# A change to a kernel

A Trainium2 kernel in raw Bass. Each change is traced through the code before it is run; then its result is given, and at the end why.

## The inputs

From the reference program:

~~~python
D_MODEL = 1024
BATCH = 1
SEQ = 256
DEPTH = 2
HEAD_DIM = 64
ROPE_THETA = 500000.0
ROPE_DIM = HEAD_DIM // 4
NORM_EPS = 1e-6
Q_BLOCK = 128
NEG = -1e30
D_FF = 4 * D_MODEL
A_HEADS = 4
A_NOPE = HEAD_DIM - ROPE_DIM
A_VDIM = HEAD_DIM
A_KV_RANK = 128
IDX_HEADS = 4
IDX_DIM = 32
IDX_ROPE = IDX_DIM // 4
DSA_TOPK = 256
B_WIDTH = 256
S5_GROUP = 16
S5_GROUPS = B_WIDTH // S5_GROUP
S5_STATE = 64
S5_DT_MIN = 1e-3
S5_DT_MAX = 1e-1
C_HEADS = 8
C_KV_HEADS = 2
C_GROUP = C_HEADS // C_KV_HEADS
CMP_BLOCK = 32
CMP_STRIDE = 16
SEL_BLOCK = 64
SEL_TOPN = 16
SEL_FORCE = 1e9
WINDOW = 512
D_MIX = A_HEADS * A_VDIM + B_WIDTH + C_HEADS * HEAD_DIM
IN_SIZES = (
    A_HEADS * HEAD_DIM,
    A_KV_RANK,
    ROPE_DIM,
    IDX_HEADS * IDX_DIM,
    IDX_DIM,
    IDX_HEADS,
    B_WIDTH,
    C_HEADS * HEAD_DIM,
    6 * C_KV_HEADS * HEAD_DIM,
    3 * C_HEADS,
)
N_IN = sum(IN_SIZES)
kernel_name = "hybrid_dsa_s5_nsa_parallel_heads"
~~~

The reference program's inputs, by name, type and shape:

~~~text
x: float32 [1, 256, 1024]
positions: int32 [1, 256]
ln1_g: float32 [2, 1024]
w_in: float32 [2, 1024, 2124]
kv_norm_g: float32 [2, 128]
w_uk: float32 [2, 128, 4, 48]
w_uv: float32 [2, 128, 4, 64]
s5_lambda_re: float32 [2, 16, 64]
s5_lambda_im: float32 [2, 16, 64]
s5_log_step: float32 [2, 16]
s5_b_re: float32 [2, 16, 64, 16]
s5_b_im: float32 [2, 16, 64, 16]
s5_c_re: float32 [2, 16, 16, 64]
s5_c_im: float32 [2, 16, 16, 64]
s5_d: float32 [2, 16, 16]
s5_glu_w: float32 [2, 256, 256]
s5_glu_b: float32 [2, 256]
cmp_pos_k: float32 [2, 32, 64]
cmp_pos_v: float32 [2, 32, 64]
cmp_k_w1: float32 [2, 2048, 64]
cmp_k_w2: float32 [2, 64, 64]
cmp_v_w1: float32 [2, 2048, 64]
cmp_v_w2: float32 [2, 64, 64]
gain_a: float32 [2, 256]
gain_b: float32 [2, 256]
gain_c: float32 [2, 512]
w_out: float32 [2, 1024, 1024]
ln2_g: float32 [2, 1024]
w_up: float32 [2, 1024, 4096]
w_down: float32 [2, 4096, 1024]
final_g: float32 [1024]
~~~

## The kernel

This version passes the check below. Parts that the changes do not touch are left out, as marked.

~~~python
from contextlib import ExitStack
import numpy as np
import concourse.bass as bass
from concourse import mybir
F32 = mybir.dt.float32
F32R = mybir.dt.float32r
I32 = mybir.dt.int32
ALU = mybir.AluOpType
ACT = mybir.ActivationFunctionType
AX = mybir.AxisListType
PART = 128
D_MODEL = 1024
# ... lines 13 to 22 left out
A_HEADS, A_RANK, A_NOPE = 4, 128, HD - ROT
# ... lines 24 to 31 left out
C_HEADS, C_KV, C_GRP = 8, 2, 4
# ... lines 33 to 45 left out
O_VS = O_KS + C_KV * HD
O_KW = O_VS + C_KV * HD
O_VW = O_KW + C_KV * HD
# ... lines 49 to 77 left out
    def __init__(self, sem, per, seed=0):
        self.sem, self.per, self.seed, self.made = sem, per, seed, 0
    def by(self, ins, n=1):
        ins.then_inc(self.sem, n)
        self.made += n
        return ins
    def at(self, layer, k):
        return layer * self.per + (self.seed + k)
class Steps:
    def __init__(self, eng, sem):
        self.eng, self.sem, self.n = eng, sem, 0
# ... lines 89 to 95 left out
def trunk(nc, x_in, positions, ln1_g, w_in, kv_norm_g, w_uk, w_uv, s5_lambda_re, s5_lambda_im,
# ... lines 97 to 100 left out
    with ctx:
# ... lines 102 to 216 left out
        gate = sb("gate", [PART, TT, 3 * C_HEADS])
# ... lines 218 to 220 left out
        ex = tab_zone[:, 0:4 * 384].rearrange("p (b n) -> p b n", b=4)
        sc = sc_zone[:].rearrange("p (b n) -> p b n", b=4)
        pT = ptmp[:].rearrange("p b n -> p (b n)").rearrange("p (b n) -> p b n", b=4)
        pn = dtmp[:, 0:3].rearrange("p b n -> p (b n)").rearrange("p (b n) -> p b n", b=4)
        nmx = sb("nmx", [PART, 4, TT])
        sm = sb("sm", [PART, 4, TT])
        cf = sb("cf", [PART, 4, TT])
# ... lines 228 to 312 left out
        gate_sb = sig("gate_sb", 1)
        a_flag = sig("a_flag", 1)
        abias_sb = sig("abias_sb", 1)
        UNITS = C_HEADS + A_HEADS // 2
        s_ps = sig("s_ps", UNITS)
        s_sb = sig("s_sb", UNITS)
        e_sb = sig("e_sb", UNITS)
        cf_sb = sig("cf_sb", UNITS)
        pn_sb = sig("pn_sb", UNITS)
        pT_ps = sig("pT_ps", UNITS)
        pT_sb = sig("pT_sb", UNITS)
        pv_done = sig("pv_done", UNITS)
# ... lines 325 to 353 left out
        pairs = [("C", br, b) for br in range(2) for b in range(4)] + [("A", 0, b) for b in range(2)]
        C_PAIRS = C_HEADS
        HI_OUT = (None, 1, 3, 5)
        def load_b(eng, lyr, s):
            for i, bsrc in enumerate((s5_b_re, s5_b_im)):
                eng.dma_start(braw[:, i], bsrc[lyr].rearrange("(j g) p h -> (g p) j h", g=2)).then_inc(s.sem, 16)
        def load_c(eng, lyr):
            for i, csrc in enumerate((s5_c_re, s5_c_im)):
# ... lines 362 to 379 left out
        def load_params(eng, lyr, s, parts=("rows", "k", "v")):
# ... lines 381 to 387 left out
            for i, (a, b) in enumerate(((cmp_k_w1, cmp_k_w2), (cmp_v_w1, cmp_v_w2))):
# ... lines 389 to 409 left out
        def _(sp):
# ... lines 411 to 435 left out
            for L in range(DEPTH):
# ... lines 437 to 478 left out
                for c in range(1, CHUNKS):
                    up(c)
                    down(c - 1)
                    if L == DEPTH - 1 and c == 1:
                        sp.dma_start(fg, final_g.rearrange("(o d) -> o d", o=1).to_broadcast([PART, D_MODEL])).then_inc(fg_in.sem, 16)
# ... lines 484 to 491 left out
        def _(pool):
# ... lines 493 to 506 left out
            def ts(o, a, s1, s2, op0, op1=ALU.bypass):
                pool.nop(nofuse=True)
# ... lines 509 to 538 left out
            def prep_rest(occ):
# ... lines 540 to 554 left out
                zr = S(13).unsqueeze(2).to_broadcast([PART, PAIRS, 16])
                zi = S(15).unsqueeze(2).to_broadcast([PART, PAIRS, 16])
# ... lines 557 to 567 left out
            def prep_powers(occ):
# ... lines 569 to 576 left out
                for n in (1, 2, 4):
                    tt(pmag[:, :, n + 1:2 * n + 1], pmag[:, :, 1:n + 1],
                       pmag[:, :, n:n + 1].to_broadcast([PART, PAIRS, n]), ALU.mult, False)
# ... lines 580 to 584 left out
            def prep_near(occ):
                pool.wait_ge(prep_a.sem, prep_a.at(occ, 1))
                A = [pa[:, i, :, CQ:0:-1].unsqueeze(3).to_broadcast([PART, PAIRS, CQ, 16]) for i in range(2)]
                B = [bb[:, i].unsqueeze(2).to_broadcast([PART, PAIRS, CQ, 16]) for i in range(2)]
                prep_w.by(cmul(bp[:, :, 0], bp[:, :, 1], A[0], A[1], B[0], B[1], *W))
            def double(e, n, m):
                w = [e[:, i, :, n:n + 1].to_broadcast([PART, PAIRS, m]) for i in range(2)]
# ... lines 592 to 594 left out
            def prep_outputs(occ):
# ... lines 596 to 598 left out
                pool.memset(rot[:, 1, :, 0:1], 0.0)
                pool.tensor_copy(rot[:, 0, :, 1], pw[:, 0, :, CQ])
                step(pool.tensor_copy(rot[:, 1, :, 1], pw[:, 1, :, CQ]), False)
                step(pool.memset(dec[:, :, 0:1], 0.0), False)
                step(pool.tensor_copy(dec[:, :, 1:NC], pmag[:, :, CQ:CQ + 1].to_broadcast([PART, PAIRS, NC - 1])))
                for n in (1, 2, 4, 8):
                    step(double(rot, n, n))
                if occ == 0:
                    rstd(0, 2, rkv[:], stat[:, 2:4], A_RANK)
                prep_r.by(double(rot, 16, 15))
            def prep_far(occ):
                pool.wait_ge(ct_sb.sem, ct_sb.at(occ, 1))
                A = [pa[:, i, :, 0:CQ].unsqueeze(3).to_broadcast([PART, PAIRS, CQ, 16]) for i in range(2)]
                B = [ct[:, occ, i].unsqueeze(2).to_broadcast([PART, PAIRS, CQ, 16]) for i in range(2)]
                tt(ca[:, :, 0], A[0], B[0], ALU.mult, False)
                tt(W[0], A[1], B[1], ALU.mult, False)
                tt(ca[:, :, 1], A[0], B[1], ALU.mult, False)
                tt(W[1], A[1], B[0], ALU.mult)
                tt(ca[:, :, 0], ca[:, :, 0], W[0], ALU.add, False)
                prep_c.by(pool.tensor_tensor(ca[:, :, 1], ca[:, :, 1], W[1], ALU.subtract))
            def rstd(L, k, o, ss, n, scale=1.0):
                pool.wait_ge(sq_sum.sem, sq_sum.at(L, k))
                w = o.shape[1]
                mean = pst[:, 4 * (k - 1):4 * (k - 1) + w]
                ts(mean, ss, scale / n, EPS, ALU.mult, ALU.add)
                r_made.by(pool.tensor_tensor(o, mean, half_neg[:, 0:w], ALU.pow))
            def masks():
                pool.wait_ge(zeros.sem, 1)
                for a in (0, 256):
                    select(cmask[:, a:a + PART], [[-1, PART]], ALU.is_ge, NEG, 0, 1)
                select(mask8[:], [[-16, 8]], ALU.is_ge, 0.0, 0, 1)
                select(mask8[:], [[16, 8]], ALU.is_ge, 0.0, 15, -1)
                select(mhalf[:], [[-64, 2]], ALU.is_ge, 0.0, 0, 1)
                select(mhalf[:], [[64, 2]], ALU.is_ge, 0.0, 63, -1)
                select(mquart[:], [[-32, 4]], ALU.is_ge, 0.0, 0, 1)
                select(mquart[:], [[32, 4]], ALU.is_ge, 0.0, 31, -1)
                for t, fill in ((cadd, NEG), (cone, 0.0)):
                    select(t[:], [[PART, TT], [-CSTR, 16]], ALU.is_ge, fill, -(CMP - 1), 1)
                step(pool.memset(cadd[:, :, N_CMP:16], NEG))
                consts.by(pool.memset(cone[:, :, N_CMP:16], 0.0))
            masks()
            prep(0)
            prep_powers(0)
            prep_rest(0)
            load_params(pool, 0, cmp0, ("k", "v"))
            for L in range(DEPTH):
                if L:
                    pool.wait_ge(tile_sb.sem, tile_sb.at(L, 1))
                    input_rows(pool, L)
                    lags_out(pool, L)
                    lags_in(pool, L)
                if L == 0:
                    prep_outputs(0)
                if L:
                    rstd(L, 2, rkv[:], stat[:, 2:4], A_RANK)
                else:
                    pool.wait_ge(ct_ps.sem, ct_ps.at(L, 1))
                    load_c(pool, L + 1)
                def lo_out(n):
                    pool.wait_ge(lo_made.sem, lo_made.at(L, n))
                    pool.wait_ge(hi_made.sem, hi_made.at(L, n + 1))
                    lo_made.by(pool.tensor_tensor(w_lo[:, n % RING, :], raw[:, n % RING, :],
                                                  w_hi[:, n % RING, :].bitcast(F32), ALU.subtract))
                def keys_w():
                    pool.wait_ge(ks_roped.sem, ks_roped.at(L, 1))
                    pool.wait_ge(tile_sb.sem, tile_sb.at(L, 5))
                    kw = proj[:, :, O_KW:O_KW + C_KV * HD].rearrange("p t (h w) -> p t h w", w=HD)[:, :, :, 0:ROT]
                    c4, s4 = (t[:].unsqueeze(2).to_broadcast([PART, TT, C_KV, ROT]) for t in (rc, rs))
                    A, B = (dtmp[:, 3, a:a + 64].rearrange("p (t h m) -> p t h m", t=TT, h=C_KV) for a in (384, 448))
                    tt(A, kw, c4, ALU.mult, False)
                    tt(B[:, :, :, 0:HALF], kw[:, :, :, HALF:ROT], s4[:, :, :, 0:HALF], ALU.mult, False)
                    tt(B[:, :, :, HALF:ROT], kw[:, :, :, 0:HALF], s4[:, :, :, HALF:ROT], ALU.mult)
                    kw_roped.by(pool.tensor_tensor(kw, A, B, ALU.add))
                def gates():
                    pool.wait_ge(gate_in.sem, gate_in.at(L, 1))
                    ts(gate[:], gate[:], 0.5, 0.5, ALU.mult, ALU.add)
                    c_gate = gate[:].rearrange("p t (h n) -> p t h n", n=3)[:, :, :, 0]
                    gate_sb.by(pool.tensor_tensor(c_gate, c_gate, cone[:, :, 0:1].to_broadcast([PART, TT, C_HEADS]),
                                                  ALU.mult))
                keys_w()
# ... lines 679 to 693 stand in the diff
                    if p == 5:
                        pool.wait_ge(topped.sem, topped.at(L, 1))
                        pool.nop(nofuse=True)
                        a_flag.by(pool.tensor_scalar(abias, isc, -2e38, NEG, ALU.is_gt, ALU.mult))
                        pool.wait_ge(a_flag.sem, a_flag.at(L, 1))
                        select(abias[:, 0:PART], [[-1, PART]], ALU.is_ge, NEG, 0, 1)
                        abias_sb.by(pool.affine_select(out=abias[:, 256:384], in_=abias[:, 256:384], compare_op=ALU.is_ge,
                                                       fill=NEG, base=0, pattern=[[-1, PART]], channel_multiplier=1))
                def add_squares(o, i):
                    return pool.tensor_tensor(o_sq[:, o], o_sq[:, o], o_sq[:, i], ALU.add)
                pool.wait_ge(osq.sem, osq.at(L, 1))
                step(add_squares(2, 3), False)
                pool.wait_ge(osq.sem, osq.at(L, 3))
                step(add_squares(slice(4, 6), slice(6, 8)))
                o_added.by(add_squares(4, 5))
                pool.wait_ge(osq.sem, osq.at(L, 4))
                o_added.by(add_squares(0, 1))
                rstd(L, 3, rg[:], stat[:, 4:10], 1.0)
                rstd(L, 4, r2[:], stat[:, 10:12], D_MODEL)
                if L < DEPTH - 1:
                    pool.wait_ge(h_lo_made.sem, h_lo_made.at(L, 24))
                    pool.wait_ge(h_hi_made.sem, h_hi_made.at(L, 24))
                    load_b(pool, L + 1, first)
                    load_params(pool, L + 1, params)
                    prep(L + 1)
                    prep_powers(L + 1)
                    prep_rest(L + 1)
                    prep_near(L + 1)
                    prep_outputs(L + 1)
                    pool.wait_ge(prep_r.sem, prep_r.at(L + 1, 1))
                    prep_far(L + 1)
                if L < DEPTH - 1:
                    rstd(L + 1, 1, r1[:], stat[:, 0:2], D_MODEL)
            for t in range(TT):
                pool.wait_ge(tail_sq.sem, 2 * t + 2)
                mean = tail[:, 4 + t:5 + t]
                tt(mean, tail[:, 2 * t:2 * t + 1], tail[:, 2 * t + 1:2 * t + 2], ALU.add)
                ts(mean, mean, 1.0 / D_MODEL, EPS, ALU.mult, ALU.add)
                pool.tensor_tensor(r1[:, t:t + 1], mean, half_neg[:, 0:1], ALU.pow).then_inc(tail_r.sem, 1)
        @block.scalar
        def _(act):
            step = Steps(act, a_steps)
            def s5_exp(occ):
                step_s5.by(act.activation(sp[:, 0, :], lam[2][:, occ], ACT.Exp))
                act.wait_ge(lrs_s5.sem, lrs_s5.at(occ, 1))
                mag_s5.by(act.activation(sp[:, 1, :], sp[:, 21, :], ACT.Exp))
            def s5_trig(occ):
                act.wait_ge(den_s5.sem, den_s5.at(occ, 1))
                step(act.activation(sp[:, 8, :], sp[:, 2, :], ACT.Sin))
                trig_s5.by(act.activation(sp[:, 9, :], sp[:, 3, :], ACT.Sin))
            def h_parts(L, stage, gains, ks=range(KB)):
                for k in ks:
                    act.wait_ge(xT_ps.sem, xT_ps.at(L, (4 if stage == 2 else 0) + k // 2 + 1))
                    h_hi_made.by(act.activation(h_hi[:, k, :], xT_rows(k, stage),
                                                ACT.Copy, scale=gains[:, k:k + 1]))
            def hi(L, n):
                act.wait_ge(raw_in[n % RING].sem, raw_in[n % RING].at(L, landed(n)))
                act.wait_ge(used.sem, used.at(L, n + 1 - RING))
                hi_made.by(act.activation(w_hi[:, n % RING, 0:width(n)], raw[:, n % RING, 0:width(n)], ACT.Copy))
            def sums(L, c, s):
                for t in range(TT):
                    m = act.activation(projf[:, 0:D_MODEL], x[:, t, :], ACT.Square, accum_out=stat[:, c + t:c + t + 1])
                    if t < TT - 1:
                        step(m)
                s(m)
            for b in range(4):
                cols = slice(b * SEQ, (b + 1) * SEQ)
                act.dma_start(x[:, :, cols], x_in.rearrange("o (t p) d -> p (o t) d", p=PART)[:, :, cols])\
                    .then_inc(x_loaded[b].sem, 16)
            load_b(act, 0, first0)
            act.wait_ge(zeros.sem, 1)
            step(act.activation(sp[:, 23, :], half_neg[:], ACT.Exp))
            def vectors(i, src, a, b):
                act.wait_ge(vec_ps.sem, i)
                vec_sb.by(act.activation(vcol[:, :, a:b], src[:, 0:DEPTH * (b - a)].rearrange("p (l n) -> p l n", l=DEPTH),
                                         ACT.Copy))
            vectors(1, pb[6], 0, 40)
            act.wait_ge(vec_sb.sem, 1)
            for L in range(DEPTH):
                if L == 0:
# ... lines 774 to 859 left out
                def s5_tables():
                    act.wait_ge(sw_ps.sem, sw_ps.at(L, 1))
                    for i, b in enumerate((1, 2, 3, 0)):
# ... lines 863 to 877 left out
                def k_turned(br):
                    act.wait_ge(k_ps.sem, k_ps.at(L, br + 1))
                    k_sb.by(act.activation(kT[:, br], pb[(3, 4)[br]][:, 0:SEQ], ACT.Copy))
# ... lines 881 to 935 left out
                gate_in.by(act.activation(gate[:], proj[:, :, O_GT:O_GT + 24], ACT.Tanh, scale=0.5))
# ... lines 937 to 948 left out
                for p in range(UNITS + 2):
                    if p < UNITS:
                        act.wait_ge(s_sb.sem, s_sb.at(L, p + 1))
                        if p >= 2:
                            act.wait_ge(pn_sb.sem, pn_sb.at(L, p - 1))
                        for m in range(2):
                            i = 2 * (p % 2) + m
                            for t, (a, b) in enumerate(((0, PART), (PART, 384))):
                                w = act.activation(ex[:, i, a:b], sc[:, i, a:b], ACT.Exp, scale=-1.0,
                                                   bias=nmx[:, i, t:t + 1], accum_out=sm[:, i, t:t + 1])
                                if (m, t) != (1, 1):
                                    step(w, False)
                        e_sb.by(w)
# ... lines 962 to 1015 left out
                act.wait_ge(pv_done.sem, pv_done.at(L, UNITS))
# ... lines 1017 to 1065 left out
        def _(dve):
# ... lines 1067 to 1082 left out
            step_put.by(dve.tensor_copy(vrow_a[32:40].rearrange("p l (g n) -> p l g n", g=2),
                                        step_rows.unsqueeze(3).to_broadcast([8, DEPTH, 2, HD])))
# ... lines 1085 to 1088 left out
            tt(ang[:], pos_f[:].unsqueeze(2).to_broadcast([PART, TT, nf]),
               freq[:].unsqueeze(1).to_broadcast([PART, TT, nf]), ALU.mult)
# ... lines 1091 to 1115 left out
            def den(occ):
                dve.wait_ge(den_s5.sem, den_s5.at(occ, 1))
                rden_s5.by(dve.reciprocal(sp[:, 10, :], sp[:, 7, :]))
            def rope(o, src, heads, cos_t, sin_t, n, scratch=(dtmp[:, 4], dtmp[:, 5])):
                m = 2 * n
                c4 = cos_t[:].unsqueeze(2).to_broadcast([PART, TT, heads, m])
                s4 = sin_t[:].unsqueeze(2).to_broadcast([PART, TT, heads, m])
                A, B = [t[:, 0:TT * heads * m].rearrange("p (t h m) -> p t h m", t=TT, h=heads) for t in scratch]
# ... lines 1124 to 1129 left out
            for L in range(DEPTH):
# ... lines 1131 to 1151 left out
                if L == 0:
# ... lines 1153 to 1155 left out
                    dve.memset(cf[:], 0.0).then_inc(x_new.sem, 3)
# ... lines 1157 to 1163 left out
                c2, s2 = (rot[:, i].rearrange("p j c -> p (j c)").unsqueeze(1).to_broadcast([PART, 2, SEQ]) for i in range(2))
                A0, A1 = (pa[:, i, :, 0:CQ].unsqueeze(3).to_broadcast([PART, PAIRS, CQ, 16]) for i in range(2))
                B0, B1 = (ct[:, L, i].unsqueeze(2).to_broadcast([PART, PAIRS, CQ, 16]) for i in range(2))
                far = dtmp[:, 0:2].rearrange("p b n -> p (b n)").rearrange("p (j s h) -> p j s h", j=PAIRS, s=CQ)
                N0, N1 = (pa[:, i, :, CQ:0:-1].unsqueeze(3).to_broadcast([PART, PAIRS, CQ, 16]) for i in range(2))
                M0, M1 = (bb[:, i].unsqueeze(2).to_broadcast([PART, PAIRS, CQ, 16]) for i in range(2))
# ... lines 1170 to 1230 left out
                def index_heads():
                    dve.wait_ge(tile_sb.sem, tile_sb.at(L, 1))
                    step(dve.tensor_copy(iqr[:], proj[:, :, O_IQ:O_IQ + PART]))
                    step(dve.tensor_copy(ikr[:], proj[:, :, O_IK:O_IK + I_DIM].unsqueeze(2).to_broadcast(
                        [PART, TT, 4, I_DIM])))
                    A, B = rope(None, heads_of(proj, O_IQ, 4, I_DIM)[:, :, :, 0:2 * I_HALF], 4, ric, ris, I_HALF)
                    tt(heads_of(iqr, 0, 4, I_DIM)[:, :, :, 0:2 * I_HALF], A, B, ALU.add)
                    A, B = rope(None, heads_of(proj, O_IK, 1, I_DIM)[:, :, :, 0:2 * I_HALF], 1, ric, ris, I_HALF)
                    ix_roped.by(dve.tensor_tensor(ikr[:, :, :, 0:2 * I_HALF],
                                                  A.to_broadcast([PART, TT, 4, 2 * I_HALF]),
                                                  B.to_broadcast([PART, TT, 4, 2 * I_HALF]), ALU.add))
# ... lines 1242 to 1244 left out
                def latent_heads():
                    dve.wait_ge(tile_sb.sem, tile_sb.at(L, 2))
                    A, B = rope(None, heads_of(proj, O_AQ, 4, HD)[:, :, :, 0:ROT], 4, rc, rs, HALF)
                    tt(heads_of(proj, O_AQ, 4, HD)[:, :, :, 0:ROT], A, B, ALU.add)
                    A, B = rope(None, heads_of(proj, O_KR, 1, ROT), 1, rc, rs, HALF)
                    a_roped.by(dve.tensor_tensor(ak[:, :, :, 0:ROT], A.to_broadcast([PART, TT, 4, ROT]),
                                                 B.to_broadcast([PART, TT, 4, ROT]), ALU.add))
                    dve.wait_ge(a_roped.sem, a_roped.at(L, 1))
                def queries():
                    dve.wait_ge(q_copied.sem, q_copied.at(L, 1))
                    A, B = rope(None, heads_of(proj, O_CQ, 8, HD)[:, :, :, 0:ROT], 8, rc, rs, HALF)
                    q_roped.by(dve.tensor_tensor(heads_of(cqr, 0, 8, HD)[:, :, :, 0:ROT], A, B, ALU.add))
                    dve.wait_ge(q_roped.sem, q_roped.at(L, 1))
                def keys(tiles, o, s):
                    dve.wait_ge(tile_sb.sem, tile_sb.at(L, tiles))
                    v = heads_of(proj, o, 2, HD)[:, :, :, 0:ROT]
                    A, B = rope(None, v, 2, rc, rs, HALF, (dtmp[:, 3, 384:448], dtmp[:, 3, 448:512]))
                    s.by(dve.tensor_tensor(v, A, B, ALU.add))
                    dve.wait_ge(s.sem, s.at(L, 1))
                def index_sum():
                    for h in range(I_HEADS):
                        dve.wait_ge(rel_sb.sem, rel_sb.at(L, h + 1))
                        for t, (a, b) in enumerate(((0, PART), (PART, 384))):
                            if h == 0:
                                ts(isc[:, a:b], rel[:, 0, a:b], cs[:, 3, 4 * t:4 * t + 1], None, ALU.mult, wait=t == 1)
                            else:
                                step(stt(isc[:, a:b], rel[:, h, a:b], cs[:, 3, 4 * t + h:4 * t + h + 1], isc[:, a:b],
                                         ALU.mult, ALU.add), t == 1)
                    isc_made.by(dve.tensor_tensor(isc, isc, cmask[:], ALU.add))
                    dve.wait_ge(isc_made.sem, isc_made.at(L, 1))
                def top8_of_rest():
                    step.all()
                    dve.nop(nofuse=True)
                    for a, b, c in ((0, PART, 0), (PART, 384, 8)):
                        step(dve.max(top8[:, c:c + 8], isc[:, a:b]), False)
                    step.all()
                    dve.nop(nofuse=True)
                    for a, b, c in ((0, PART, 0), (PART, 384, 8)):
                        step(dve.match_replace(isc[:, a:b], top8[:, c:c + 8], isc[:, a:b], -3e38), False)
                def all_topped():
                    step.all()
                    topped.by(dve.memset(top8[:, 0:1], 0.0))
                def y_cube():
                    dve.wait_ge(y_sq.sem, y_sq.at(L, 1))
                    y_in.by(stt(y2, yt, 1.0, pb[7][:], ALU.add, ALU.mult))
                def y_gelu():
                    dve.wait_ge(y_th.sem, y_th.at(L, 1))
                    y_g.by(stt(yc, y2, 1.0, pb[7][:], ALU.add, ALU.mult))
                def y_glu():
                    dve.wait_ge(yk_half.sem, yk_half.at(L, 1))
                    dve.wait_ge(glu_th.sem, glu_th.at(L, 1))
                    b_made.by(stt(yg, pb[7][:], 1.0, yt, ALU.add, ALU.mult))
                def c_open1():
                    dve.wait_ge(c1_ps.sem, c1_ps.at(L, 1))
                    c1, x1, h1 = (t.rearrange("p (g n) -> p g n", n=16)[:, 0:C_KV, 0:N_CMP]
                                  for t in (pb[5][:, 0:48], gt[:, 1, :], gt[:, 0, :]))
                    step(dve.tensor_copy(cpos[:], pb[5][:, 32:33]))
                    ts(x1, c1, cpos[:], None, ALU.add, wait=False)
                    ts(h1, c1, cpos[:], 0.5, ALU.add, ALU.mult)
                    step(stt(gt[:, 2, :], gt[:, 1, :], 0.044715, gt[:, 1, :], ALU.mult, ALU.mult))
                    tanh_in.by(stt(gt[:, 1, :], gt[:, 2, :], 1.0, gt[:, 1, :], ALU.add, ALU.mult))
                def c_gelu():
                    step.all()
                    dve.wait_ge(tanh_c.sem, tanh_c.at(L, 1))
                    step(stt(gt[:, 1, :], gt[:, 2, :], 1.0, gt[:, 0, :], ALU.add, ALU.mult))
                    gelu_c.by(dve.tensor_copy(gvr[:].rearrange("p (j g) n -> p j g n", g=2),
                                              gt[:, 1, :].rearrange("p (g n) -> p g n", g=2).unsqueeze(1)
                                              .to_broadcast([PART, 4, 2, 16])))
                def c_keys():
                    dve.wait_ge(c2_ps.sem, c2_ps.at(L, 1))
                    tt(kbd[:], pb[4][:, 0:32].rearrange("p (g n) -> p g n", g=2),
                       mhalf[:].unsqueeze(2).to_broadcast([PART, 2, 16]), ALU.mult, False)
                    c2_sb.by(dve.tensor_tensor(vbd, pb[4][:, HD:2 * HD].unsqueeze(1).to_broadcast([PART, C_KV, HD]),
                                               mask2[:].unsqueeze(2).to_broadcast([PART, C_KV, HD]), ALU.mult))
                p2 = pc2[:].rearrange("p t h n -> p (t h) n")
                def c_max():
                    dve.wait_ge(cs_ps.sem, cs_ps.at(L, 1))
                    ps = pb[4][:, 0:SEQ].rearrange("p (h n) -> p h n", n=16)
                    for t in range(TT):
                        step(stt(ps[:, 8 * t:8 * t + 8], ps[:, 8 * t:8 * t + 8], HD ** -0.5,
                                 cadd[:, t, :].unsqueeze(1).to_broadcast([PART, 8, 16]), ALU.mult, ALU.add), t == 1)
                    step(dve.tensor_reduce(cs[:, 0, :], ps, AX.X, ALU.max))
                    cs_max.by(dve.tensor_tensor(p2, ps, cs[:, 0, :].unsqueeze(2).to_broadcast([PART, 16, 16]), ALU.subtract))
                def c_probs():
# ... lines 1329 to 1334 stand in the diff
                                                 cs[:, 1, :].unsqueeze(2).to_broadcast([PART, 16, 16]), ALU.mult))
                top = top8_of_rest
                def keys_s():
                    keys(4, O_KS, ks_roped)
                if L == 0:
                    behind = {9: (far_re2, far_re3), 10: (near_re, near_re2), 11: (near_re3, near_im),
                              12: (near_im2, near_im3), 13: (far_im,), 14: (latent_heads,), 15: (far_im2, far_im3),
                              16: (queries,), 18: (keys_s,),
                              19: (s5_lags, s5_sums_read, s5_states, index_sum, s5_states_back)}
                else:
                    behind = {13: (index_sum,), 14: (top,), 15: (latent_heads, top), 16: (queries, top), 17: (top,), 18: (top,),
                              19: (keys_s, s5_sums_read, s5_states, s5_states_back)}
                if L:
                    s5_lags()
                else:
                    far_re()
                    lo(8)
                index_heads()
                for n in range(9 if L == 0 else 8, 20):
                    lo(n)
                    for work in behind.get(n, ()):
                        work()
                D = int(L == 0)
                between = {0: [], 1: [c_open1], 2: [c_gelu], 3: [c_keys], 4: [], 5: [],
                           6: [], 7: [], 8: [], 9: [], 10: [], 11: []}
                for p, work in ((3, y_cube), (4, y_gelu), (5, c_max), (6 + D, c_probs), (9, y_glu)):
                    between[p].append(work)
                for p in ((0, 1, 2, 3, 4, 5, 6, 6) if L == 0 else (0, 0, 2)):
                    between[p].append(top)
                between[6].append(all_topped)
                assert 8 * sum(works.count(top) for works in (*behind.values(), *between.values())) == TOPK
                for p in range(UNITS + 2):
                    if p < UNITS:
                        mask = cmask if pairs[p][0] == "C" else abias
                        dve.wait_ge(s_ps.sem, s_ps.at(L, p + 1))
                        if p == C_PAIRS:
                            dve.wait_ge(abias_sb.sem, abias_sb.at(L, 1))
                        if p >= 2:
                            dve.wait_ge(e_sb.sem, e_sb.at(L, p - 1))
                        dve.nop(nofuse=True)
                        for m in range(2):
                            i = 2 * (p % 2) + m
                            for t, (a, b) in enumerate(((0, PART), (PART, 384))):
                                w = dve.tensor_tensor_reduce(sc[:, i, a:b], pb[m][:, a:b], mask[:, a:b],
                                                             -(HD ** -0.5), 3e38, ALU.add, ALU.min,
                                                             nmx[:, i, t:t + 1])
# ... lines 1381 to 1401 stand in the diff
                dve.wait_ge(lo_made.sem, lo_made.at(L, 24))
                lo(24)
                dve.wait_ge(r_made.sem, r_made.at(L, 3))
                last = {}
                for s, (half, g, _, banks) in enumerate(OUT):
                    dve.wait_ge(used.sem, used.at(L, OUT_DONE[s]))
                    if half in last:
                        dve.wait_ge(x_new.sem, x_new.at(L, 2 * last[half] + 2))
                    for t in range(TT):
                        dst = x[:, t, half * 512:(half + 1) * 512]
                        x_new.by(stt(dst, pb[banks[t]][:], rg[:, 2 * g + t:2 * g + t + 1], dst,
                                     ALU.mult, ALU.add))
                    last[half] = s
                    for n in ((25,), (26,), (27,), (28, 29), (30,), ())[s]:
                        lo(n)
                    if s == 4:
                        h_rest(16, g2[:, L], lambda k: xT_rows(k, 2), UP_ORDER, 0, 2)
                h_rest(16, g2[:, L], lambda k: xT_rows(k, 2), UP_ORDER, 2, 6)
                lo(31)
                def square(c):
                    par = c % 2
                    if c:
                        dve.wait_ge(zlo_sb.sem, zlo_sb.at(L, c))
                    dve.wait_ge(relu_sb.sem, relu_sb.at(L, c + 1))
                    zsq_sb.by(dve.tensor_tensor(z_sq, z_relu, z_relu, ALU.mult))
                    dve.wait_ge(zhi_sb.sem, zhi_sb.at(L, c + 1))
                    zlo_sb.by(dve.tensor_tensor(z_lo[:, par].rearrange("p f t -> p (f t)"), z_sq,
                                                z_hi[:, par].rearrange("p f t -> p (f t)").bitcast(F32), ALU.subtract))
                for n in range(up_at(1), up_at(1) + 4):
                    lo(n)
                square(0)
                for n in range(down_at(0), down_at(0) + 4):
                    lo(n)
                square(1)
                for c in range(2, CHUNKS):
                    if L < DEPTH - 1 and c == 3:
                        den(L + 1)
                    for n in range(up_at(c), up_at(c) + 8):
                        lo(n)
                    square(c)
                for n in range(down_at(CHUNKS - 1), PIECES):
                    lo(n)
                dve.wait_ge(r_made.sem, r_made.at(L, 4))
                tt(r2[:], r2[:], r2[:], ALU.mult)
                if L < DEPTH - 1:
                    for half in range(2):
                        if half == 0:
                            dve.wait_ge(down_ps.sem, down_ps.at(L, 1))
                        for t in range(TT):
                            if (half, t) == (1, 0):
                                dve.wait_ge(down_t0.sem, down_t0.at(L, 1))
                            if (half, t) == (1, 1):
                                dve.wait_ge(used.sem, used.at(L, PIECES))
                            dst = x[:, t, half * 512:(half + 1) * 512]
                            x_new.by(stt(dst, pb[4 + 2 * t + half][:], r2[:, t:t + 1], dst, ALU.mult, ALU.add))
                            if (half, t) == (0, 1):
                                lo(0, 1)
                            if (half, t) == (1, 0):
                                h_rest(0, g1[:, L + 1], lambda k: xT_rows(k, 0), first=0, count=2, ahead=1)
            def scaled(t):
                dve.wait_ge(tail_r.sem, t + 1)
                if t == 0:
                    dve.wait_ge(fg_in.sem, 16)
                for half in range(2):
                    dst = x[:, t, half * 512:(half + 1) * 512]
                    stt(dst, dst, r1[:, t:t + 1], fg[:, half * 512:(half + 1) * 512], ALU.mult, ALU.mult)\
                        .then_inc(fin_x.sem, 1)
            for t in range(TT):
                for half in range(2):
                    dve.wait_ge(tail_ps.sem, 2 * t + half + 1)
                    dst = x[:, t, half * 512:(half + 1) * 512]
                    x_new.by(stt(dst, pb[4 + 2 * t + half][:], r2[:, t:t + 1], dst, ALU.mult, ALU.add))
                    if (t, half) == (1, 0):
                        dve.wait_ge(x_new.sem, x_new.at(DEPTH - 1, 14))
                        scaled(0)
            dve.wait_ge(x_new.sem, x_new.at(DEPTH, 0))
            scaled(1)
        @block.tensor
        def _(pe):
            pe.nop().then_inc(used.sem, RING)
# ... lines 1482 to 1497 left out
            for L in range(DEPTH):
# ... lines 1499 to 1530 left out
                def tile(i, after={}):
# ... lines 1532 to 1536 left out
                    for q in range(4):
# ... lines 1538 to 1541 left out
                        for kk in range(2):
                            k = 2 * q + kk
                            for t in range(TT):
                                o = pb[4 + 2 * (i % 2) + t][:, 0:w]
                                tok = slice(t * PART, (t + 1) * PART)
# ... lines 1547 to 1616 left out
                def index_scores():
# ... lines 1618 to 1622 left out
                    for t, (a, n) in enumerate(((0, PART), (PART, SEQ))):
                        for h in range(I_HEADS):
                            d = slice(I_DIM * h, I_DIM * h + I_DIM)
# ... lines 1626 to 1714 left out
                def s5_far():
                    pe.wait_ge(ez_made.sem, ez_made.at(L, 1))
                    pe.wait_ge(y_open.sem, y_open.at(L, 1))
                    for g in range(2):
                        if g:
                            pe.wait_ge(y_open.sem, y_open.at(L, 2))
                        h = slice(64 * g, 64 * g + 64)
# ... lines 1722 to 1762 left out
                def c_values():
                    pe.wait_ge(pcT_sb.sem, pcT_sb.at(L, 1))
                    for b in (0, 2, 1, 3):
                        if b == 1:
                            pe.wait_ge(c_open.sem, c_open.at(L, 2))
                        d = slice(32 * b, 32 * b + 32)
                        c_open.by(mm(pb[5 + b // 2][:, (b % 2) * SEQ:(b % 2 + 1) * SEQ],
                                     vbd[d].rearrange("p g d -> p (g d)"), pcT[d], False, b < 3))
                def out_piece(n, half, q, banks, start, stop):
                    ready(n)
                    for kk in range(2):
                        k = 2 * q + kk
                        for t in range(TT):
                            tok = slice(t * PART, (t + 1) * PART)
# ... lines 1777 to 1792 left out
                for p in range(UNITS + 4):
                    if p < UNITS:
                        kind, br, b = pairs[p]
# ... lines 1796 to 1800 left out
                        if (kind, br) == ("C", 1):
                            pe.wait_ge(k_sb.sem, k_sb.at(L, 2))
                        if kind == "A":
                            pe.wait_ge(ak_sb.sem, ak_sb.at(L, 1))
                            pe.wait_ge(aq_sb.sem, aq_sb.at(L, 1))
                        q, k = (cqrT[:, b], kT[:, br]) if kind == "C" else (aqT[:, b], akT[:, b])
                        for t, (a, n) in enumerate(((0, PART), (PART, SEQ))):
                            for m in range(2):
                                d = slice(HD * m, HD * m + HD)
                                w = mm(pb[m][:, a:a + n], q[d, t * PART:(t + 1) * PART], k[d, 0:n], t == 0, True)
                        s_ps.by(w)
                    if 3 <= p < UNITS + 3:
                        v = p - 3
                        pe.wait_ge(pn_sb.sem, pn_sb.at(L, v + 1))
# ... lines 1815 to 1819 left out
                        for m in range(2):
                            for c in range(3):
                                w = pe.transpose(pb[2 + m][:, c * PART:(c + 1) * PART],
                                                 pn[:, 2 * (v % 2) + m, c * PART:(c + 1) * PART], ident[:])
                        pT_ps.by(w)
                    if p >= 4:
                        v = p - 4
                        kind, br, b = pairs[v]
# ... lines 1828 to 1834 left out
                        if kind == "C":
                            o = pb[5 + b // 2][:, (b % 2) * SEQ:(b % 2 + 1) * SEQ]
                            col = (O_VS, O_VW)[br]
                            vs = [[proj[:, t, col + HD * m:col + HD * m + HD] for m in range(2)] for t in range(TT)]
# ... lines 1839 to 1841 left out
                        last = (kind == "A" or b > 2) and br == (kind == "C")
# ... lines 1843 to 1857 left out
                for s, (half, g, qs, banks) in enumerate(OUT[1:], 1):
# ... lines 1859 to 1869 left out
                def up(c):
                    if c >= 2:
                        pe.wait_ge(relu_sb.sem, relu_sb.at(L, c - 1))
                    for q in range(4):
# ... lines 1874 to 1876 left out
                        for kk in range(2):
                            k = UP_ORDER[2 * q + kk] if c == 0 else 2 * q + kk
                            for f in range(4):
                                col = slice(kk * 512 + f * PART, kk * 512 + (f + 1) * PART)
                                m = mm3(pb[2 * (c % 2) + f // 2][:, (f % 2) * SEQ:(f % 2 + 1) * SEQ],
                                        w_hi[:, q, col], w_lo[:, q, col], h_hi[:, k, :], h_lo[:, k, :],
# ... lines 1883 to 1886 left out
                def down_mm(c, f, t, half, stop):
                    tok = slice(t * PART, (t + 1) * PART)
# ... lines 1889 to 1932 left out
def kernel(**inputs):
# ... lines 1934 to 1937 left out
    for name in _INS:
        a = np.ascontiguousarray(inputs[name])
        arrays[f"in_{name}"] = a
        args.append(nc.dram_tensor(f"in_{name}", a.shape, mybir.dt.from_np(a.dtype), kind="ExternalInput").ap())
    out = nc.dram_tensor("out", (1, SEQ, D_MODEL), F32, kind="ExternalOutput").ap()
# ... lines 1943 to 1945 left out
~~~

## The check

Each version is built for the chip and then run in the instruction-level simulator with its race detector on. The run must end, and the outputs must be finite and agree with the reference within bounds. A version can fail by a data race, a semaphore race, a deadlock, NaN or inf, wrong values, a read of memory that it has not written, or a refusal by the build. The simulator fills memory that was never written with NaN and refuses most reads of bytes that still belong to an earlier tile.

## Change 1, to the kernel above

~~~diff
--- before.py
+++ after.py
@@ -679,15 +679,22 @@
                 gates()
                 lo_out(20)
                 for p in range(UNITS):
+                    kind, br, b = pairs[p]
                     pool.wait_ge(cf_sb.sem, cf_sb.at(L, p + 1))
                     if p >= 2:
                         pool.wait_ge(pT_ps.sem, pT_ps.at(L, p - 1))
-                    pair = slice(2 * (p % 2), 2 * (p % 2) + 2)
-                    for t, (a, b) in enumerate(((0, PART), (PART, 384))):
-                        w = pool.tensor_tensor(pn[:, pair, a:b], ex[:, pair, a:b],
-                                               cf[:, pair, t:t + 1].to_broadcast([PART, 2, b - a]), ALU.mult)
-                        if t == 0:
-                            step(w, False)
+                    for m in range(2):
+                        i = 2 * (p % 2) + m
+                        for t, (a, z) in enumerate(((0, PART), (PART, 384))):
+                            pool.nop(nofuse=True)
+                            if kind == "C":
+                                col = 12 * m + 3 * b + 1 + br
+                                w = pool.tensor_scalar(pn[:, i, a:z], ex[:, i, a:z], cf[:, i, t:t + 1],
+                                                       gate[:, t, col:col + 1], ALU.mult, ALU.mult)
+                            else:
+                                w = pool.tensor_scalar(pn[:, i, a:z], ex[:, i, a:z], cf[:, i, t:t + 1], None, ALU.mult)
+                            if (m, t) != (1, 1):
+                                step(w, False)
                     pn_sb.by(w)
                     if p in HI_OUT:
                         lo_out(20 + HI_OUT.index(p))
@@ -1329,6 +1336,7 @@
                     dve.wait_ge(cs_exp.sem, cs_exp.at(L, 1))
                     step(dve.tensor_reduce(cs[:, 1, :], p2, AX.X, ALU.add))
                     step(dve.reciprocal(cs[:, 2, :], cs[:, 1, :]))
+                    dve.wait_ge(gate_sb.sem, gate_sb.at(L, 1))
                     by_block = [cs[:, i, :].rearrange("p (t j g) -> p t j g", t=TT, g=2) for i in (1, 2)]
                     tt(by_block[0], by_block[1], gate[:].rearrange("p t (g j n) -> p n t j g", g=2, n=3)[:, 0], ALU.mult)
                     pc_made.by(dve.tensor_tensor(pc[:].rearrange("p t h n -> p (t h) n"), p2,
@@ -1381,21 +1389,6 @@
                                 if (m, t) != (1, 1):
                                     step(w, False)
                         s_sb.by(w)
-                    if 1 <= p <= UNITS:
-                        v = p - 1
-                        kind, br, b = pairs[v]
-                        both = slice(2 * (v % 2), 2 * (v % 2) + 2)
-                        dve.wait_ge(e_sb.sem, e_sb.at(L, v + 1))
-                        if v >= 2:
-                            dve.wait_ge(pn_sb.sem, pn_sb.at(L, v - 1))
-                        w = dve.reciprocal(cf[:, both], sm[:, both])
-                        if kind == "C":
-                            step(w)
-                            if v == 0:
-                                dve.wait_ge(gate_sb.sem, gate_sb.at(L, 1))
-                            w = dve.tensor_tensor(cf[:, both], cf[:, both], gate[:].rearrange("p t (g j n) -> p n j g t", g=2, n=3)
-                                                  [:, 1 + br, b], ALU.mult)
-                        cf_sb.by(w)
                     for work in between.get(p, ()):
                         work()
                 h_rest(8, gm[:, L], out_rows, K_ORDER)
~~~

### Trace

1. The diff, in order.
 - Hunk 1, Pool's loop over `UNITS`: one broadcast `tensor_tensor` per column range becomes four `tensor_scalar` calls. They write `pn[:, i, a:z]` and read `ex`, `cf[:, i, t:t+1]` and, for kind C, `gate[:, t, col:col+1]`. A `pool.nop` stands before each. The waits on `cf_sb` and `pT_ps` and the increment of `pn_sb` remain.
 - Hunk 2, `c_probs` on VectorE: a wait on `gate_sb` is added before the read of `gate`.
 - Hunk 3, VectorE's unit loop: the block under `if 1 <= p <= UNITS` goes. With it go the waits on `e_sb` (v + 1), `pn_sb` (v - 1) and `gate_sb`, the `reciprocal` from `sm` to `cf`, the multiply by `gate`, and `cf_sb.by(w)`.

2. Gate index. The old view was `gate[:].rearrange("p t (g j n) -> p n j g t", g=2, n=3)[:, 1 + br, b]`. With 24 columns, j is 4, so column = 12g + 3j + n. The new `col = 12 * m + 3 * b + 1 + br` takes g = m, j = b, n = 1 + br. First unit, m = 0, b = 0, br = 0: column 1. Unit 7, m = 1, b = 3, br = 1: 12 + 9 + 2 = 23, the last valid column. The rename of the range end to `z` keeps `b` from `pairs[p]` intact inside the t loop. The index is right.

3. Operands. `pn`, `ex`, `cf` and `gate` are on-chip tensors that Pool already touches (`gates()` runs there, and the old multiply read `cf` and `ex`). `cf[:, i, t:t+1]` and `gate[:, t, col:col+1]` are both [128, 1]. `gate`'s allocation gives no dtype beside its shape, exactly as for `cf`, so both take the same default of `sb`, and two pointer scalars of one dtype satisfy the rule the Trainium skill's page "VectorE: DVE Perf Modes" gives for that engine; for Pool the skill does not say. None of them is PSUM. The call for kind A omits a second operation; the builder's default for `tensor_scalar` is not printed, and nothing printed refuses it.

4. Gate visibility. `gates()` runs on Pool before the loop and ends with `gate_sb.by(...)`. Does the new read of `gate` have a wait of its own? The increment is on the last instruction of `gates()`, and Pool's loop shows no wait on `gate_sb`. The new reads at columns 1 and 2 mod 3 take what `ts(gate[:], ...)` wrote. The skill's page "GPSIMD Engine Reference" says that a core starts its share of the next Pool instruction after finishing its share of this one, and that reads across cores' partitions need the semaphore. Here each partition reads its own data. `lo_out(20)` also stands between, and Pool's first new read lies behind the `cf_sb` wait. Whether the detector wants more depends on whether that wait can be met at all, which the next step takes up.

5. Who raises `cf_sb`? Pool waits `pool.wait_ge(cf_sb.sem, cf_sb.at(L, p + 1))`. With `sig("cf_sb", UNITS)`, UNITS = 8 + 2 = 10 and `at(layer, k) = layer * per + seed + k`, the target for L = 0, p = 0 is seed + 1, and for L = 0, p = 9 it is seed + 10. The passing code raised it in the VectorE block for p = 1 to 10, so v = 0 to 9: ten increments per layer, which equals `per`. Could a left-out line on ACT or elsewhere raise it as well? Ten per layer already fill the budget of 10. A further increment would shift every later target and let Pool pass before `cf` was written, which the passing version does not do. So the removed block is the sole producer.

6. Does the diff move that increment? Hunk 1 writes only `pn_sb.by(w)`. Hunk 2 adds only a wait. Hunk 3 removes `cf_sb.by(w)` with no substitute. The headers agree that nothing else shifted: 15 to 22 lines gives +7, matching 1329 to 1336; then 6 to 7 gives +8, matching 1381 to 1389. ACT's unit loop is unchanged and ends with `e_sb.by(w)`, not `cf_sb`. After the change `cf_sb` has no increment.

7. First trip, L = 0, p = 0. TensorE makes scores and raises `s_ps` to 1. VectorE runs its four `tensor_tensor_reduce` and raises `s_sb` to 1. ACT runs its `Exp` calls and raises `e_sb` to 1. Pool, after `keys_w()`, `gates()` and `lo_out(20)`, waits for `cf_sb` at 1. The value stays at its seed. Pool never issues the first new multiply, so `pn_sb` stays at 0.

8. Who stalls next? ACT at p = 2 needs `pn_sb.at(L, p - 1)` = 1 and stops, so `e_sb` stays at 2. TensorE's transposes at p = 3 (v = 0) need `pn_sb` at 1 and stop. VectorE at p = 3 passes `e_sb.at(L, 2)` if the scores have come, and at p = 4 needs `e_sb` at 3 and stops. The cycle is not even needed: the root is a wait without a producer. Could another path release Pool? Its queue is in order and the wait stands alone in it, so no.

9. The other losses. The `reciprocal` that filled `cf` is gone as well, leaving the memset `dve.memset(cf[:], 0.0)`. Had Pool passed the wait, every `pn` would be ex times 0, giving wrong values. No printed line recomputes `cf` from `sm`. This lies behind the stall and is never reached.

10. Hunk 2's wait. In `c_probs`, `gate_sb.at(L, 1)` is raised by `gates()`, ahead of Pool's stuck loop, so this wait could be met. At L = 0 `c_probs` is placed at p = 6 + D = 7, and VectorE stops at p = 4, so it is not reached. It causes no fault.

11. Weighing. The gate index, scalar shapes and added wait close. A race in the new Pool reads cannot arise first, because they lie behind a wait that nothing satisfies. The refusal by the build over a missing second operation rests on an unprinted default. The unmet `cf_sb` target is certain on every schedule: Pool stops at unit 0 of layer 0, followed by ACT, TensorE and VectorE. The forecast is a deadlock.

Verdict before the run: it deadlocks (chance of passing: 2 in 100).

### Result

The version deadlocked.

~~~text
DeadlockException: Deadlock detected!
simulate(): machine quiescent with 16 timeline(s) still parked — deadlock:
  Core 0: PL is stuck at I-730 (EventSemaphore, just before kernel.py:692): cf_sb (Sem216) is 0 and must be >= 1. Nothing found on this core adds to it.
  Core 0: PE is stuck at I-4268 (EventSemaphore, just before kernel.py:1815): pn_sb (Sem217) is 0 and must be >= 1. PL I-737 (TensorScalarPtr, kernel.py:692) would add 1, but comes 4 instructions after I-730, where PL is stuck; 19 more instructions would add to it.
  Core 0: DVE is stuck at I-2770 (TensorTensor, kernel.py:1076): c2_ps (Sem201) is 0 and must be >= 1. PE I-4278 (Matmult, kernel.py:1477) would add 1, but comes 9 instructions after I-4268, wher
~~~

## Trying a fix

Steps 5 and 6 found it: PL is stuck with `cf_sb` 0 and nothing adding to it; PE's `pn_sb` and DVE's `c2_ps` waits follow (DVE's text is cut). Step 9's lost reciprocal must return with the increment, on VectorE, behind its `e_sb` and `pn_sb` waits.

~~~diff
--- before.py
+++ after.py
@@ -1390,4 +1390,11 @@
                                     step(w, False)
                         s_sb.by(w)
+                    if 1 <= p <= UNITS:
+                        v = p - 1
+                        both = slice(2 * (v % 2), 2 * (v % 2) + 2)
+                        dve.wait_ge(e_sb.sem, e_sb.at(L, v + 1))
+                        if v >= 2:
+                            dve.wait_ge(pn_sb.sem, pn_sb.at(L, v - 1))
+                        cf_sb.by(dve.reciprocal(cf[:, both], sm[:, both]))
                     for work in between.get(p, ()):
                         work()
~~~

Ten increments per layer again match `sig("cf_sb", UNITS)`. `e_sb` orders the reciprocal after the sums, and `pn_sb` orders it after Pool's use of the same half of `cf` two units earlier. Pool alone now applies the gate, once, to kind C. The remaining risk is Pool's read of `gate` without a `gate_sb` wait: its columns come from `ts`, which likely waits for its own result, and the later write touches other columns. Chance of passing: 85 in 100.

The patched version passed the check.

The run confirms that reciprocal and increment together end the deadlock; it tested neither wait alone, and the patched version was not run on a chip. The patch cures the fault. It keeps what change 1 moved, the gate factor of the units in Pool's `tensor_scalar`; the reciprocal, which change 1 dropped and did not move, is back on VectorE. The try's "likely waits for its own result" guesses at left-out lines of `ts`.

## Why change 1 failed

The deciding rule, that a wait needs a producer, comes from the code and the message. Before the change, the deleted VectorE block met Pool's wait: it raised `cf_sb` once per unit, behind the write of `cf`. A chip would hang too: the Trainium skill's page "Debugging Trainium Hangs" lists unsatisfiable semaphore waits as a cause (not run).

The trace in hindsight. Steps 5 and 6 decided it.

Step 8 is false at "at p = 4 needs `e_sb` at 3 and stops": VectorE parks earlier, in `c_keys` at p = 3, on `c2_ps`. Step 10 repeats it with "VectorE stops at p = 4"; the right value is p = 3.

Step 5 excluded producers in left-out lines by a budget argument, which the message confirms. Step 3's doubt about the omitted second operation is settled for the build, which accepted it. Step 4's open detector question is answered by the patched version, which keeps Pool's `gate` reads without a `gate_sb` wait in the loop; that settles nothing about the chip. Step 9's second fault, `cf` left at 0.0, is absent there.

To carry over. When a change deletes a block, list each increment and each value it produced, and match them against the waits and reads that remain, here `cf_sb` and `cf`.
